# A change to a kernel

A Trainium2 kernel in Tile. Each change is traced through the code before it is run; then its result is given, and at the end why.

## The inputs

From the reference program:

~~~python
D_MODEL = 1024
BATCH = 1
SEQ = 1024
DEPTH = 2
POOL_WINDOWS = (2, 4, 8, 16)
POOL_GROUP = D_MODEL // 8
POOL_WIDTH = POOL_GROUP * len(POOL_WINDOWS)
SSM_D_INNER = D_MODEL
SSM_HEAD_DIM = 64
SSM_HEADS = SSM_D_INNER // SSM_HEAD_DIM
SSM_GROUPS = 2
SSM_STATE = 128
SSM_CONV = 4
SSM_CHUNK = 128
SSM_CONV_DIM = SSM_D_INNER + 2 * SSM_GROUPS * SSM_STATE
EVEN_IN = POOL_WIDTH + SSM_D_INNER + SSM_CONV_DIM + SSM_HEADS
EVEN_MIX = POOL_WIDTH + SSM_D_INNER
FOX_HEADS = 8
FOX_HEAD_DIM = 64
FOX_WIDTH = FOX_HEADS * FOX_HEAD_DIM
MLA_HEADS = 8
MLA_NOPE = 64
MLA_ROPE = 32
MLA_V = 64
MLA_Q_RANK = 512
MLA_KV_RANK = 256
ROPE_THETA = 10000.0
ODD_IN = 3 * FOX_WIDTH + FOX_HEADS + MLA_Q_RANK + MLA_KV_RANK + MLA_ROPE
ODD_MIX = FOX_WIDTH + MLA_HEADS * MLA_V
ATTN_BLOCK = 128
D_FF = -(-8 * D_MODEL // (3 * 256)) * 256
DEEPNORM_ALPHA = (2 * DEPTH) ** 0.25
DEEPNORM_BETA = (8 * DEPTH) ** -0.25
N_EVEN = (DEPTH + 1) // 2
N_ODD = DEPTH // 2
LN_EPS = 1e-5
RMS_EPS = 1e-6
~~~

The reference program's inputs, by name, type and shape:

~~~text
x: float32 [1, 1024, 1024]
even_w_in: float32 [1, 1024, 3088]
pool_w: float32 [1, 4, 128, 128]
pool_scale: float32 [1, 512]
conv_w: float32 [1, 4, 1536]
conv_b: float32 [1, 1536]
dt_bias: float32 [1, 16]
a_log: float32 [1, 16]
d_skip: float32 [1, 16]
ssm_norm_w: float32 [1, 1024]
even_w_out: float32 [1, 1536, 1024]
odd_w_in: float32 [1, 1024, 2344]
fgate_b: float32 [1, 8]
q_norm_w: float32 [1, 512]
w_uq: float32 [1, 512, 768]
kv_norm_w: float32 [1, 256]
w_ukv: float32 [1, 256, 1024]
odd_w_out: float32 [1, 1024, 1024]
ffn_w_gate: float32 [2, 1024, 2816]
ffn_w_up: float32 [2, 1024, 2816]
ffn_w_down: float32 [2, 2816, 1024]
ln_mix_g: float32 [2, 1024]
ln_mix_b: float32 [2, 1024]
ln_ffn_g: float32 [2, 1024]
ln_ffn_b: float32 [2, 1024]
~~~

## The kernel

This version passes the check below. Parts that the changes do not touch are left out, as marked.

~~~python
import math
from contextlib import ExitStack
import numpy as np
import concourse.bass as bass
import concourse.tile as tile
from concourse import mybir
from concourse._compat import with_exitstack
F32 = mybir.dt.float32
F32R = mybir.dt.float32r
BF16 = mybir.dt.bfloat16
AF = mybir.ActivationFunctionType
ALU = mybir.AluOpType
AX = mybir.AxisListType
PSUM = bass.MemoryType.PSUM
P = 128
T = 1024
D = 1024
KT = D // P
NT = T // P
D_FF = 2816
NFF = D_FF // P
POOL_WINDOWS = (2, 4, 8, 16)
ALPHA = 4.0 ** 0.25
LN_EPS = 1e-5
RMS_EPS = 1e-6
BIG_NEG = -3.0e38
NCH = T // P
V_CONVW, V_CONVB, V_NORMW, V_DSKIP, V_PSCALE, V_QN, V_KVN, V_DTB, V_FGB, V_ALOG, V_LN, V_N = (
    0, 48, 60, 68, 76, 80, 84, 86, 87, 88, 104, 152)
C_ID, C_TRI, C_TMASK, C_SEL, C_CNT, C_N = 0, 128, 256, 384, 416, 480
def run_all(gen):
    for _ in gen:
        pass
def weave(chain, fill, done):
    live = True
    def pull():
        nonlocal live
        if live:
            try:
                next(fill)
            except StopIteration:
                live = False
    for want in chain:
        if isinstance(want, str):
            while want not in done:
                assert live, want
                pull()
        else:
            for _ in range(want):
                pull()
    while live:
        pull()
class Trunk:
    def __init__(self, ctx, tc, ap):
        self.tc = tc
        self.nc = tc.nc
        self.ap = ap
        self.big = ctx.enter_context(tc.tile_pool(name="big", bufs=47))
        self.cst = ctx.enter_context(tc.tile_pool(name="cst", bufs=1))
        self.sm = ctx.enter_context(tc.tile_pool(name="sm", bufs=4))
        self.pp = ctx.enter_context(tc.tile_pool(name="pp", bufs=1, space=PSUM))
        self.uid = 0
        self.ahead = 1
        self.tail = 4
        self.dma_ahead = 2
        self.w_fox = (1, 1, 2, 2)
        self.lag_fox, self.lag_mla = 1, 1
        self.w_lat = (4, 4, 5, 5)
        self.w_mla = (1, 1, 1, 1)
        self.constants()
    def nm(self, s):
        self.uid += 1
        return f"{s}_{self.uid}"
    def slot(self, shape=(P, 1024), dt=F32, name="b"):
        return self.big.tile(list(shape), dt, tag="big", name=self.nm(name))
    def ps(self, tag, bufs):
        return self.pp.tile([P, 1024 if tag == "pa" else 512], F32, tag=tag, name=self.nm(tag), bufs=bufs)
    def pa(self):
        return self.ps("pa", 2)
    def pb(self):
        return self.ps("pb", 2)
    def pc(self, w):
        return self.ps(("pv", "pf")[w % 2], 1)
    def small(self, shape, tag, dt=F32, bufs=4):
        return self.sm.tile(list(shape), dt, tag=tag, name=self.nm(tag), bufs=bufs)
    def constants(self):
        nc, c = self.nc, self.cst
        self.con = c.tile([P, C_N], F32, name="con")
        nc.sync.dma_start(out=self.con, in_=self.ap["consts"])
        self.vec = c.tile([P, V_N], F32, name="vec")
        nc.scalar.dma_start(out=self.vec, in_=self.ap["vecs"])
        self.ident = self.con[:, C_ID:C_ID + P]
        self.tri = self.con[:, C_TRI:C_TRI + P]
        self.cnt = self.con[:, C_CNT:C_CNT + 64]
        self.idb = c.tile([P, P], BF16, name="idb")
        nc.vector.tensor_copy(out=self.idb, in_=self.ident)
        self.mskb = c.tile([P, P], BF16, name="mskb")
        nc.vector.tensor_scalar(out=self.mskb, in0=self.con[:, C_TMASK:C_TMASK + P],
                                scalar1=BIG_NEG, scalar2=None, op0=ALU.mult)
        self.zerob = c.tile([P, P], BF16, name="zerob")
        nc.vector.memset(self.zerob, 0.0)
        self.ones = c.tile([P, P], F32, name="ones")
        nc.vector.memset(self.ones, 1.0)
        self.sel = c.tile([P, 24], F32R, name="sel")
        nc.vector.tensor_copy(out=self.sel, in_=self.con[:, C_SEL:C_SEL + 24])
    def hi(self, out, in_, scale=None):
        if scale is None:
            self.nc.scalar.copy(out=out, in_=in_)
        else:
            self.nc.scalar.activation(out=out, in_=in_, func=AF.Copy if isinstance(scale, float) else AF.Identity,
                                      scale=scale)
    def lo(self, out, in_, hi, scale=None, eng=None):
        eng = eng or self.nc.vector
        if scale is None:
            eng.tensor_tensor(out=out, in0=in_, in1=hi.bitcast(F32), op=ALU.subtract)
        else:
            eng.scalar_tensor_tensor(out=out, in0=in_, scalar=scale, in1=hi.bitcast(F32),
                                     op0=ALU.mult, op1=ALU.subtract)
    def split(self, src, scale=None, eng=None, cols=1024, name="s"):
        h = self.slot((P, cols), F32R, name + "h")
        l = self.slot((P, cols), F32R, name + "l")
        self.hi(h, src, scale)
        self.lo(l, src, h, scale, eng)
        return h, l
    def load_raw(self, src, cols=1024, q=None, name="w"):
        raw = self.slot((P, cols), F32, name + "r")
        (q or self.nc.sync).dma_start(out=raw, in_=src)
        return raw
    def weight(self, src, cols=1024, eng=None, q=None, name="w"):
        raw = self.load_raw(src, cols, q, name)
        return self.split(raw, cols=cols, eng=eng, name=name)
    def mm3_y(self, out, pairs):
        n = len(pairs)
        mm = self.nc.tensor.matmul
        for i, (lh, ll, rh, rl) in enumerate(pairs):
            mm(out=out, lhsT=lh, rhs=rh, start=i == 0, stop=False)
            mm(out=out, lhsT=lh, rhs=rl, start=False, stop=False)
            mm(out=out, lhsT=ll, rhs=rh, start=False, stop=i == n - 1)
            if i % 4 == 3 or i == n - 1:
                yield
    def feat(self, w, xT, half, out):
        run_all(self.feat_y(w, xT, half, out))
    def feat_y(self, w, xT, half, out):
        wh, wl = (a.rearrange("p (k f) -> p k f", f=P) for a in w)
        s = slice(half * 512, half * 512 + 512)
        yield from self.mm3_y(out, [(wh[:, k], wl[:, k], xT[k][0][:, s], xT[k][1][:, s]) for k in range(len(xT))])
    def feat2_y(self, w, xT, ps):
        for h in range(2):
            yield from self.feat_y(w, xT, h, ps[:, h * 512:(h + 1) * 512])
    def tok_mm_y(self, t, lhs, ws, ps):
        ts = slice(t * P, (t + 1) * P)
        for h in range(2):
            s = slice(h * 512, h * 512 + 512)
            yield from self.mm3_y(ps[:, s], [(lhs[k][0][:, ts], lhs[k][1][:, ts], ws[k][0][:, s], ws[k][1][:, s])
                                             for k in range(len(lhs))])
    def tok_mm(self, t, lhs, ws):
        ps = self.pa()
        run_all(self.tok_mm_y(t, lhs, ws, ps))
        return ps
# ... lines 160 to 172 left out
    def ln_vecs(self, g, b):
        out = []
        for v in (g, b):
            s = self.slot(name="lnv")
            self.nc.gpsimd.dma_start(out=s, in_=v.partition_broadcast(P))
            out.append(s)
        return out
    def ln_stats(self, acc):
        nc = self.nc
        st = self.small((P, 2, 6), "bnst")
        for c in range(2):
            nc.vector.bn_stats(out=st[:, c, :], in_=acc[:, c * 512:(c + 1) * 512])
        mv = self.small((P, 2), "bnmv")
        nc.vector.bn_aggr(out=mv, in_=st)
        return mv, self.rsqrt_small(mv[:, 1:2], 1, LN_EPS)
    def make_xT(self, accs, half, xT, ln):
        nc = self.nc
        s = slice(half * 512, half * 512 + 512)
        for k in range(KT):
            ps = self.pb() if k % 2 else self.pc(k // 2)
            for j in range(4):
                nc.tensor.transpose(out=ps[:, j * P:(j + 1) * P],
                                    in_=accs[half * 4 + j][:, k * P:(k + 1) * P], identity=self.ident)
            raw = self.slot((P, 512), name="xr")
            c = V_LN + 16 * ln + k
            nc.scalar.activation(out=raw, in_=ps, func=AF.Identity, scale=self.vec[:, c:c + 1],
                                 bias=self.vec[:, c + 8:c + 9])
            self.hi(xT[k][0][:, s], raw)
            self.lo(xT[k][1][:, s], raw, xT[k][0][:, s], eng=nc.gpsimd if k % 2 else nc.vector)
    def new_xT(self):
        return [(self.slot(dt=F32R, name="xh"), self.slot(dt=F32R, name="xl")) for _ in range(KT)]
    def finish(self, accs, gb, evac, ln=None, store=None, nxt=None):
        nc = self.nc
        if ln is None:
            gb = self.ln_vecs(*gb)
            for t in range(NT):
                evac(t)
                acc = accs[t]
                mv, r = self.ln_stats(acc)
                nc.vector.scalar_tensor_tensor(out=acc, in0=acc, scalar=mv[:, 0:1], in1=gb[0],
                                               op0=ALU.subtract, op1=ALU.mult)
                nc.vector.scalar_tensor_tensor(out=acc, in0=acc, scalar=r, in1=gb[1], op0=ALU.mult, op1=ALU.add)
                nc.sync.dma_start(out=store[t * P:(t + 1) * P, :], in_=acc)
            return
        self.xT = xT = self.new_xT()
        for t in range(NT):
            evac(t)
            if t in (0, 2):
                next(nxt)
            acc = accs[t]
            mv, r = self.ln_stats(acc)
            nmr = self.small((P, 1), "nmr")
            nc.vector.scalar_tensor_tensor(out=nmr, in0=mv[:, 0:1], scalar=-1.0, in1=r, op0=ALU.mult, op1=ALU.mult)
            nc.scalar.activation(out=acc, in_=acc, func=AF.Identity, scale=r, bias=nmr)
            if t % 4 == 3:
                self.make_xT(accs, t // 4, xT, ln)
        def late():
            v = self.ln_vecs(*gb)
            for t in range(NT):
                nc.gpsimd.tensor_tensor(out=accs[t], in0=accs[t], in1=v[0], op=ALU.mult)
                nc.vector.tensor_tensor(out=accs[t], in0=accs[t], in1=v[1], op=ALU.add)
                if store is not None:
                    nc.gpsimd.dma_start(out=store[t * P:(t + 1) * P, :], in_=accs[t])
                yield 1
        self.late = late
    def ffn(self, l, accs, ln, store, nxt=None):
        nc, ap = self.nc, self.ap
        raw, wgu = {}, {}
        def load(j):
            if j < NFF:
                raw[j] = [self.load_raw(ap["ffn_w_gate"][l, j]), self.load_raw(ap["ffn_w_up"][l, j]),
                          self.load_raw(ap["ffn_w_down"][l, j * P:(j + 1) * P, :])]
        def split_gu(j):
            if j < NFF:
                wgu[j] = [self.split(raw[j][i], eng=nc.gpsimd, name="wgu") for i in range(2)]
        def gu(j):
            h = self.slot(name="h")
            for half in range(2):
                s = slice(half * 512, half * 512 + 512)
                pg = self.pb()
                self.feat(wgu[j][0], xT, half, pg)
                nc.scalar.activation(out=h[:, s], in_=pg, func=AF.Silu)
                pu = self.pc(half)
                self.feat(wgu[j][1], xT, half, pu)
                nc.vector.tensor_tensor(out=h[:, s], in0=h[:, s], in1=pu, op=ALU.mult)
            del wgu[j]
            return h
        first = [True]
        def down(grp, t):
            ps = self.tok_mm(t, [g[0] for g in grp], [g[1] for g in grp])
            if first[0]:
                nc.vector.scalar_tensor_tensor(out=accs[t], in0=accs[t], scalar=ALPHA, in1=ps,
                                               op0=ALU.mult, op1=ALU.add)
            else:
                nc.vector.tensor_tensor(out=accs[t], in0=accs[t], in1=ps, op=ALU.add)
        raw[0] = [self.load_raw(ap["ffn_w_gate"][l, 0]), self.load_raw(ap["ffn_w_up"][l, 0])]
        yield
        split_gu(0)
        yield
        xT = self.xT
        raw[0].append(self.load_raw(ap["ffn_w_down"][l, 0:P, :]))
        pend = []
        for j in range(NFF):
            load(j + 1)
            h = gu(j)
            if j == 0:
                run_all(self.late())
            if pend and j < NFF - self.tail + 1:
                for t in range(NT):
                    down(pend, t)
                first[0] = False
                pend = []
            split_gu(j + 1)
            pend.append((self.split(h, name="h"), self.split(raw.pop(j)[2], eng=nc.gpsimd, name="wd")))
        gb = (ap["ln_ffn_g"][l], ap["ln_ffn_b"][l])
        self.finish(accs, gb, lambda t: down(pend, t), ln, store, nxt)
    def log1p_exp(self, x, shape, sign):
        nc = self.nc
        ab, e, z = (self.small(shape, n, bufs=1) for n in ("sp_a", "sp_e", "sp_z"))
        nc.vector.scalar_tensor_tensor(out=ab, in0=x, scalar=-1.0, in1=x, op0=ALU.mult, op1=ALU.max)
        nc.scalar.activation(out=e, in_=ab, func=AF.Exp, scale=-1.0)
        nc.vector.tensor_scalar(out=z, in0=e, scalar1=2.0, scalar2=None, op0=ALU.add)
        nc.vector.reciprocal(out=z, in_=z)
        nc.vector.tensor_tensor(out=z, in0=z, in1=e, op=ALU.mult)
# ... lines 297 to 304 left out
    def tok_transpose(self, xb, n):
        nc = self.nc
        ps = self.pb()
        for c in range(NCH):
            nc.tensor.transpose(out=ps[:, c * n:(c + 1) * n], in_=xb[:, c * P:(c + 1) * P],
                                identity=self.ident[0:n, 0:n])
        x = self.small((P, NCH * n), "sp_x", bufs=1)
        nc.vector.tensor_copy(out=x, in_=ps[:, 0:NCH * n])
        return x
    def cum_rows(self, da, n, st=None):
# ... lines 315 to 322 left out
        for q in range(2):
            ps = self.pb()
            for c in range(4):
                nc.tensor.matmul(out=ps[0:32 + n, c * P:(c + 1) * P], lhsT=dup[:, 4 * q + c], rhs=self.tri,
                                 start=True, stop=True)
            s = slice(q * 512, q * 512 + 512)
            nc.scalar.copy(out=st[0:32, s], in_=ps[0:32])
            nc.scalar.copy(out=tmp[32:32 + n, s], in_=ps[32:32 + n])
            nc.vector.tensor_tensor(out=st[32:32 + n, s], in0=ps[32:32 + n], in1=tmp[32:32 + n, s].bitcast(F32),
                                    op=ALU.subtract)
        return st
    def preload(self, units, i, ws):
        raw, spl = ws
        while len(raw) < min(i + 1 + self.ahead + self.dma_ahead, len(units)):
            u = units[len(raw)]
            raw.append(self.load_raw(u[1], u[2], q=u[4] if len(u) > 4 else None) if u[1] is not None else None)
        while len(spl) < min(i + 1 + self.ahead, len(units)):
            n = len(spl)
            spl.append(self.split(raw[n], cols=units[n][2], eng=self.nc.gpsimd, name="w")
                       if raw[n] is not None else None)
            raw[n] = None
    def units_y(self, units, done, ws):
        for i, unit in enumerate(units):
            name, body = unit[0], unit[3]
            self.preload(units, i, ws)
            w, ws[1][i] = ws[1][i], None
            yield from body(w)
            done.add(name)
    def even(self, accs, scratch, nxt):
        nc, ap = self.nc, self.ap
        xT = []
        vec, con = self.vec, self.con
        R = 80
        st = {}
        c3 = lambda a: a.rearrange("p (c l) -> p c l", l=P)
        def dt_evac(ps):
            xb = self.slot(name="xb")[0:16]
            nc.scalar.activation(out=xb, in_=ps[0:16], func=AF.Identity, bias=vec[0:16, V_DTB:V_DTB + 1])
            st["xb"] = xb
        def dt_chain():
            x = self.tok_transpose(st.pop("xb"), 16)
            v3 = lambda a: a.rearrange("p (c h) -> p c h", h=16)
            dt = self.cst.tile([P, P], F32, name="dt")
            sp = self.log1p_exp(x, (P, P), 1)
            nc.vector.tensor_copy(out=dt, in_=sp)
            ea = self.cst.tile([P, 16], F32, name="ea")
# ... lines 369 to 376 left out
            acs = self.cst.tile([P, P], F32, name="acs")
            cdec = self.cst.tile([P, P], F32, name="cdec")
            dec = self.cst.tile([P, P], F32, name="dec")
# ... lines 380 to 385 left out
        def u_body(g):
            def body(w):
                ps = self.pa()
                yield from self.feat2_y(w, xT, ps)
                u_rest(g, ps)
            return body
# ... lines 392 to 408 left out
        def conv_body(dst, key, ci):
            def body(w):
                ps = self.pa()
                yield from self.feat2_y(w, xT, ps)
                y = self.slot(name="cv")
                cw = vec[:, V_CONVW + 4 * ci:V_CONVW + 4 * ci + 4]
                nc.scalar.activation(out=y, in_=ps, func=AF.Identity, scale=cw[:, 3:4],
                                     bias=vec[:, V_CONVB + ci:V_CONVB + ci + 1])
                for sh in (1, 2, 3):
                    nc.vector.scalar_tensor_tensor(out=y[:, sh:], in0=ps[:, :T - sh], scalar=cw[:, 3 - sh:4 - sh],
                                                   in1=y[:, sh:], op0=ALU.mult, op1=ALU.add)
                nc.scalar.activation(out=y, in_=y, func=AF.Silu)
                dst[key] = y
            return body
        def z_body(t):
            def body(w):
                ps = self.pa()
                yield from self.feat2_y(w, xT, ps)
                zt[t] = self.slot(name="z")
                nc.scalar.activation(out=zt[t], in_=ps, func=AF.Silu)
            return body
        wt = ap["even_wt"]
        units = [(f"u{g}", wt[g], 1024, u_body(g)) for g in range(1, 4)]
# ... lines 432 to 436 left out
        done = set()
        wo = ap["even_w_out"]
        def y_split(t):
            return self.split(ys.pop(t), scale=vec[:, V_NORMW + t:V_NORMW + t + 1], name="y")
        s1 = ([], [])
        def s1_body(i):
            def body(w):
                s1[0].append(y_split(i))
                s1[1].append(w)
                return iter(())
            return body
        def s1_mm(t):
            def body(w):
                ps = self.pa()
                yield from self.tok_mm_y(t, s1[0], s1[1], ps)
                accs.append(self.slot(name="acc"))
                nc.scalar.copy(out=accs[t], in_=ps)
            return body
        units += [(f"s{i}", wo[(4 + i) * P:(5 + i) * P, :], 1024, s1_body(i)) for i in range(4)]
        units += [(f"S{t}", None, 0, s1_mm(t)) for t in range(NT)]
        def first():
            w2 = [self.weight(ap["even_wdt"], q=nc.scalar), self.weight(wt[0])]
            for i in range(KT):
                xT.append(self.weight(ap["xT"][i * P:(i + 1) * P, :], q=(nc.sync, nc.scalar)[i % 2], name="x"))
            self.preload(units, 0, wpre)
            pss = [self.pa(), self.pa()]
            mm = nc.tensor.matmul
            for k in range(KT):
                for j in range(2):
                    wh, wl = (c3(a)[:, k] for a in w2[j])
                    for h in range(2):
                        s = slice(h * 512, h * 512 + 512)
                        o = pss[j][:, s]
                        mm(out=o, lhsT=wh, rhs=xT[k][0][:, s], start=k == 0, stop=False)
                        mm(out=o, lhsT=wh, rhs=xT[k][1][:, s], start=False, stop=False)
                        mm(out=o, lhsT=wl, rhs=xT[k][0][:, s], start=False, stop=k == KT - 1)
            dt_evac(pss[0])
            u_rest(0, pss[1])
        wpre = ([], [])
        def filler():
            first()
            yield from self.units_y(units, done, wpre)
        def bcast(cols, s, w):
            ps = self.pc(w)
            nc.tensor.matmul(out=ps, lhsT=cols, rhs=st["acr"][0:48, s], start=True, stop=True)
            return ps
        def prep_group(g):
            Bt, cbT = c3(self.slot(name="Bt")), c3(self.slot(name="cbT"))
            for q in range(2):
# ... lines 486 to 490 left out
                for c in range(4):
                    cs = slice((q * 4 + c) * P, (q * 4 + c + 1) * P)
                    nc.tensor.matmul(out=ps2[:, c * P:(c + 1) * P], lhsT=B[g][:, cs], rhs=C[g][:, cs],
                                     start=True, stop=True)
                nc.scalar.copy(out=Bt[:, q * 4:q * 4 + 4], in_=c3(ps))
                nc.vector.tensor_tensor(out=cbT[:, q * 4:q * 4 + 4], in0=c3(ps2),
                                        in1=self.tri.unsqueeze(1).to_broadcast([P, 4, P]), op=ALU.mult)
            return Bt, cbT
        def chain():
            yield "u1"
            yield from dt_chain()
            dtk, acs, dec, cdec = st["dt"], st["acs"], st["dec"], st["cdec"]
            v4 = lambda a: a.rearrange("p c (h n) -> p c h n", n=64)
            for g in range(2):
                yield f"C{g}"
                yield 2
                Bt, cbT = prep_group(g)
                for t in range(4 * g, 4 * g + 4):
                    h0 = 2 * t
                    yield f"x{t}"
                    xdt, xe, H = (c3(self.slot(name=n)) for n in ("xdt", "xe", "H"))
                    def xstep(q):
                        ps = self.pb()
                        c4 = slice(4 * q, 4 * q + 4)
                        for c in range(4):
                            nc.tensor.transpose(out=ps[:, c * P:(c + 1) * P],
                                                in_=xs[t][:, (4 * q + c) * P:(4 * q + c + 1) * P], identity=self.ident)
                        nc.vector.tensor_tensor(out=v4(xdt[:, c4]), in0=v4(c3(ps)),
                                                in1=dtk[:, c4, h0:h0 + 2].unsqueeze(3).to_broadcast([P, 4, 2, 64]),
                                                op=ALU.mult)
                        nc.gpsimd.tensor_tensor(out=v4(xe[:, c4]), in0=v4(xdt[:, c4]),
                                                in1=dec[:, c4, h0:h0 + 2].unsqueeze(3)
                                                .to_broadcast([P, 4, 2, 64]), op=ALU.mult)
                    M = []
                    def lstep(e):
                        h = 2 * t + e
                        L = self.slot(name="L")
                        l3 = c3(L)
                        for q in range(2):
                            ps = bcast(self.sel[0:48, h:h + 1].to_broadcast([48, P]),
                                       slice(q * 512, q * 512 + 512), q)
                            nc.vector.tensor_tensor(out=l3[:, q * 4:q * 4 + 4], in0=c3(ps),
# ... lines 533 to 562 left out
                    E = self.slot(name="E")
# ... lines 564 to 581 left out
                    for q in range(2):
                        ps = self.pc(q)
                        for c in range(4 * q, 4 * q + 4):
                            for e in range(2):
                                nc.tensor.matmul(out=ps[64 * e:64 * e + 64, (c % 4) * P:(c % 4 + 1) * P],
                                                 lhsT=xdt[:, c, 64 * e:64 * e + 64], rhs=M[e][:, c, :],
                                                 start=True, stop=True)
                        s = slice(q * 512, q * 512 + 512)
                        nc.vector.scalar_tensor_tensor(out=y[:, s], in0=y[:, s],
                                                       scalar=vec[:, V_DSKIP + t:V_DSKIP + t + 1], in1=ps,
                                                       op0=ALU.mult, op1=ALU.add)
                    nc.gpsimd.tensor_tensor(out=y[:, P:], in0=y[:, P:], in1=E[:, P:], op=ALU.add)
                    yield f"z{t}"
                    nc.vector.tensor_tensor(out=y, in0=y, in1=zt.pop(t), op=ALU.mult)
                    sq = self.slot(name="sq")
                    nc.scalar.activation(out=sq, in_=y, func=AF.Square)
                    if t == 0:
                        st["ssum"] = sq
                    else:
                        nc.gpsimd.tensor_tensor(out=st["ssum"], in0=st["ssum"], in1=sq, op=ALU.add)
                    ys[t] = y
        weave(chain(), filler(), done)
        raw = [self.load_raw(wo[k * P:(k + 1) * P, :]) for k in range(8, 12)]
        ws, yl = [], []
        for i in range(4):
            yl.append(y_split(4 + i))
            ws.append(self.split(raw[i], eng=nc.gpsimd, name="wo"))
        pool_y = []
        def pool_map(g):
            df = self.slot(name="df")
            nc.sync.dma_start(out=df, in_=scratch[g * P:(g + 1) * P, :])
            pw = self.small((P, P), "pw", bufs=2)
            nc.sync.dma_start(out=pw, in_=ap["pool_w"][g])
            h, l = self.slot(dt=F32R, name="ph"), self.slot(dt=F32R, name="pl")
            for q in range(2):
                s = slice(q * 512, q * 512 + 512)
                ps = self.pb()
                nc.tensor.matmul(out=ps, lhsT=pw, rhs=df[:, s], start=True, stop=True)
                sc = vec[:, V_PSCALE + g:V_PSCALE + g + 1]
                self.hi(h[:, s], ps, sc)
                self.lo(l[:, s], ps, h[:, s], sc)
            pool_y.append((h, l))
        ps = self.pc(0)
        for t in range(NT):
            nc.tensor.matmul(out=ps[:, 2 * t:2 * t + 2], lhsT=st["ssum"][:, t * P:(t + 1) * P], rhs=self.ones[:, 0:2],
                             start=True, stop=True)
        r = self.rsqrt_small(ps[:, 0:16], 16, RMS_EPS, 1.0 / D)
        for t in range(NT):
# ... lines 630 to 636 left out
            if t == 0:
                raw = [self.load_raw(wo[k * P:(k + 1) * P, :]) for k in range(4)]
            if t == 3:
                ws2 = [self.split(x, eng=nc.gpsimd, name="wo") for x in raw]
            if 2 <= t < 6:
                pool_map(t - 2)
        ws = ws2
        gb = (ap["ln_mix_g"][0], ap["ln_mix_b"][0])
        def last(t):
            ps = self.tok_mm(t, pool_y, ws)
            nc.vector.tensor_tensor(out=accs[t], in0=accs[t], in1=ps, op=ALU.add)
        self.finish(accs, gb, last, 0, None, nxt)
    def odd(self, accs, store, spill, nxt):
        nc, ap = self.nc, self.ap
        vec = self.vec
        SC_F = 0.125
        SC_M = 96.0 ** -0.5
        st = {}
        done = set()
        xT = []
        c3 = lambda a: a.rearrange("p (c l) -> p c l", l=P)
        def halves(w, src, evac):
            for h in range(2):
                ps = self.pc(1)
                yield from self.feat_y(w, src, h, ps)
                evac(ps, slice(h * 512, h * 512 + 512))
        def misc_body(w):
            kra, krb = self.slot(name="kra"), self.slot(name="krb")
            xb = self.slot(name="xb")[0:8]
            def evac(ps, s):
                nc.scalar.activation(out=xb[:, s], in_=ps[0:8], func=AF.Identity, bias=vec[0:8, V_FGB:V_FGB + 1])
                nc.vector.tensor_tensor(out=kra[64:96, s], in0=ps[64:96], in1=rope[64:96, s], op=ALU.mult)
                nc.vector.tensor_tensor(out=krb[64:96, s], in0=ps[96:128], in1=rope[96:128, s], op=ALU.mult)
            yield from halves(w, xT, evac)
            nc.gpsimd.tensor_tensor(out=kra[64:96], in0=kra[64:96], in1=krb[64:96], op=ALU.add)
            nc.vector.tensor_copy(out=krh, in_=kra[64:96])
            self.lo(krl, kra[64:96], krh, eng=nc.gpsimd)
            st["xb"] = xb
        def f_chain():
# ... lines 676 to 678 left out
            ps = self.pb()
            nc.tensor.matmul(out=ps[:, 0:64], lhsT=self.ones, rhs=lf, start=True, stop=True)
            pre = self.small((1, 64), "pre", bufs=1)
            nc.vector.tensor_copy(out=pre, in_=ps[0:1, 0:64])
# ... lines 683 to 686 left out
            st["fr"] = self.cum_rows(lf.rearrange("p (c h) -> p c h", h=8), 8, mix)
        def v_tiles(dst, vT, rows, nh, tag):
            w = 64 * nh
            per = 512 // w
            for q in range(NT // per):
                ps = self.pb()
                for c in range(per):
                    b = q * per + c
                    nc.tensor.transpose(out=ps[:, c * w:(c + 1) * w], in_=vT[rows, b * P:(b + 1) * P],
                                        identity=self.ident[rows, rows])
                for e in range(nh):
                    src = ps.rearrange("p (c e n) -> p c e n", e=nh, n=64)[:, :, e]
                    d = c3(dst[e])[:, q * per:(q + 1) * per]
                    self.hi(d[:, :, 0:64], src)
                    self.lo(d[:, :, 64:128], src, d[:, :, 0:64])
        def fox_units(p):
            def q_body(w):
                qs = [self.slot(dt=F32R, name="qs") for _ in range(2)]
                def evac(ps, s):
                    for e in range(2):
                        r = slice(64 * e, 64 * e + 64)
                        o = slice(64 - 64 * e, 128 - 64 * e)
                        self.hi(qs[e][r, s], ps[r], SC_F)
                        self.lo(qs[e][o, s], ps[r], qs[e][r, s], SC_F)
                yield from halves(w, xT, evac)
                st["q", p] = qs
            def k_body(w):
                kh = [self.slot(dt=F32R, name="kh") for _ in range(2)]
                kl = self.slot(dt=F32R, name="kl")
                def evac(ps, s):
                    for e in range(2):
                        r = slice(64 * e, 64 * e + 64)
                        o = slice(64 - 64 * e, 128 - 64 * e)
                        self.hi(kh[e][r, s], ps[r])
                        self.lo(kl[r, s], ps[r], kh[e][r, s])
                        nc.vector.tensor_copy(out=kh[e][o, s], in_=kh[e][r, s])
                yield from halves(w, xT, evac)
                st["k", p] = kh, kl
            def v_body(w):
                vT = self.slot(name="vT")
                vv = [self.slot(dt=F32R, name="vv") for _ in range(2)]
                yield from halves(w, xT, lambda ps, s: nc.scalar.copy(out=vT[:, s], in_=ps))
                v_tiles(vv, vT, slice(0, P), 2, "v")
                st["v", p] = vv
            wt = ap["odd_wt"]
            return [(f"q{p}", wt[p], 1024, q_body), (f"k{p}", wt[4 + p], 1024, k_body),
                    (f"v{p}", wt[8 + p], 1024, v_body)]
        cq, ckv = [], []
        def latent_units(base, n, wcol, width, out, name):
            raw = []
            lst = {}
            def mk(i):
                def body(w):
                    r = self.slot(name="craw")
                    sq = self.slot(name="sq")
                    def evac(ps, s):
                        nc.vector.tensor_copy(out=r[:, s], in_=ps)
                        nc.scalar.activation(out=sq[:, s], in_=ps, func=AF.Square)
                    yield from halves(w, xT, evac)
                    raw.append(r)
                    if i == 0:
                        lst["ss"] = sq
                    else:
                        nc.gpsimd.tensor_tensor(out=lst["ss"], in0=lst["ss"], in1=sq, op=ALU.add)
                    if i == n - 1:
                        yield from norm()
                return body
            def norm():
                ss = lst["ss"]
                ps = self.pb()
                for t in range(NT):
                    nc.tensor.matmul(out=ps[:, 2 * t:2 * t + 2], lhsT=ss[:, t * P:(t + 1) * P], rhs=self.ones[:, 0:2],
                                     start=True, stop=True)
                r = self.rsqrt_small(ps[:, 0:16], 16, RMS_EPS, 1.0 / width)
                yield
                rb = self.slot(name="rb")
                for q in range(2):
                    ps = self.pb()
                    for c in range(4):
                        t = 4 * q + c
                        nc.tensor.matmul(out=ps[:, c * P:(c + 1) * P], lhsT=r[:, 2 * t:2 * t + 1].to_broadcast([P, P]),
                                         rhs=self.ident, start=True, stop=True)
                    nc.scalar.copy(out=rb[:, q * 512:q * 512 + 512], in_=ps)
                yield
                for i in range(n):
                    nc.vector.tensor_tensor(out=raw[i], in0=raw[i], in1=rb, op=ALU.mult)
                    out.append(self.split(raw[i], scale=vec[:, wcol + i:wcol + i + 1], name="lat"))
                    yield
            return [(f"{name}{i}", ap["odd_wt"][base + i], 1024, mk(i)) for i in range(n)]
        kbuf = []
        def mla_units(h):
            def q_body(w):
                qr = self.slot(name="qr")
                qh, ql = self.slot(dt=F32R, name="qh"), self.slot(dt=F32R, name="ql")
                def evac(ps, s):
                    nc.scalar.mul(qr[0:64, s], ps[0:64], SC_M)
                    nc.vector.scalar_tensor_tensor(out=qr[64:128, s], in0=ps[64:128], scalar=SC_M,
                                                   in1=rope[64:128, s], op0=ALU.mult, op1=ALU.mult)
                yield from halves(w, cq, evac)
                self.hi(qh, qr)
                self.lo(ql, qr, qh)
                st["mq", h] = (qh, ql)
            def kv_body(w):
                if h < 3:
                    kbuf.append((self.slot(dt=F32R, name="kh"), self.slot(dt=F32R, name="kl")))
                    for r in (64, 96):
                        nc.vector.tensor_copy(out=kbuf[h][0][r:r + 32], in_=krh)
                        nc.vector.tensor_copy(out=kbuf[h][1][r:r + 32], in_=krl)
                kh, kl = kbuf[h % 3]
                vT = self.slot(name="vT")
                vv = [self.slot(dt=F32R, name="vv")]
                def evac(ps, s):
                    self.hi(kh[0:64, s], ps[0:64])
                    self.lo(kl[0:64, s], ps[0:64], kh[0:64, s])
                    nc.scalar.copy(out=vT[64:128, s], in_=ps[64:128])
                yield from halves(w, ckv, evac)
                v_tiles(vv, vT, slice(64, 128), 1, "m")
                st["mkv", h] = (kh, kl, vv[0])
            def body(w):
                yield from q_body([a[:, 0:512] for a in w])
                yield from kv_body([a[:, 512:768] for a in w])
            return [(f"mkv{h}", ap["w_u"][h], 768, body)]
        units = [("misc", ap["odd_wm"], 1024, misc_body)]
        for p in range(4):
            units += fox_units(p)
        units += latent_units(12, 4, V_QN, 512, cq, "cq") + latent_units(16, 2, V_KVN, 256, ckv, "ckv")
        for h in range(8):
            units += mla_units(h)
        wo = ap["odd_w_out"]
        g0 = ([], [])
        def g0_body(w):
            g0[len(g0[0]) > len(g0[1])].append(w)
            return iter(())
        def g0_mm(t):
            def body(w):
                a = self.slot(name="acc")
                nc.sync.dma_start(out=a, in_=store[t * P:(t + 1) * P, :])
                ts = slice(t * P, (t + 1) * P)
                for h in range(2):
                    s = slice(h * 512, h * 512 + 512)
                    ps = self.pc(h)
                    yield from self.mm3_y(ps, [(g0[0][k][0][:, ts], g0[0][k][1][:, ts], g0[1][k][0][:, s],
                                                g0[1][k][1][:, s]) for k in range(4)])
                    nc.vector.scalar_tensor_tensor(out=a[:, s], in0=a[:, s], scalar=ALPHA, in1=ps,
                                                   op0=ALU.mult, op1=ALU.add)
                accs.append(a)
            return body
        for i in range(4):
            units += [(f"o{i}", spill[i * P:(i + 1) * P, :], 1024, g0_body, nc.scalar),
                      (f"w{i}", wo[i * P:(i + 1) * P, :], 1024, g0_body)]
        units += [(f"G{t}", None, 0, g0_mm(t)) for t in range(NT)]
        ws = ([], [])
        for i in range(2):
            ws[0].append(self.load_raw(units[i][1]))
        yield
        for i in range(2):
            ws[1].append(self.split(ws[0][i], eng=nc.gpsimd, name="w"))
        yield
        xT.extend(self.xT)
        late = self.late
        rope = self.slot(name="rope")
        nc.scalar.dma_start(out=rope[64:128], in_=ap["rope"])
        mix = self.slot(dt=F32R, name="mix")
        krh, krl = mix[64:96], mix[96:128]
        def filler():
            yield from self.units_y(units, done, ws)
        def qk(pairs, u):
            out = []
            for i in (2 * u, 2 * u + 1):
                nk = (i + 1) * P
                ps = self.pa()
                if nk <= 512:
                    off, parts = 0, [(0, nk)]
                else:
                    off, parts = 512 - nk // 2, [(0, nk // 2), (nk // 2, nk)]
                S = ps[:, off:off + nk]
                qs = slice(i * P, (i + 1) * P)
                for a, b in parts:
                    for x, (l, r) in enumerate(pairs):
                        nc.tensor.matmul(out=S[:, a:b], lhsT=l[:, qs], rhs=r[:, a:b], start=x == 0,
                                         stop=x == len(pairs) - 1)
                        if x == 0 and b == nk:
                            nc.tensor.matmul(out=S[:, nk - P:nk], lhsT=self.idb, rhs=self.mskb, start=False,
                                             stop=False)
                out.append(S)
            return out
# ... lines 873 to 895 left out
        def pv(prob, vv, u, ot, e):
# ... lines 897 to 923 left out
            tmp = self.small((64, 256), "otmp", bufs=2)
            nc.scalar.copy(out=tmp, in_=po[64:128, 0:256])
            nc.vector.tensor_tensor(out=ot[0][64 * e:64 * e + 64, u * 256:(u + 1) * 256], in0=po[0:64, 0:256],
                                    in1=tmp, op=ALU.add)
            if e == 1 and u == NT // 2 - 1:
                nc.scalar.dma_start(out=spill[ot[1] * P:(ot[1] + 1) * P, :], in_=ot[0])
        def bias_row(h):
            nF = self.slot(name="nF")
            for q in range(2):
                s = slice(q * 512, q * 512 + 512)
                ps = self.pb()
                nc.tensor.matmul(out=ps, lhsT=self.sel[0:40, 16 + h:17 + h].to_broadcast([40, P]),
                                 rhs=st["fr"][0:40, s], start=True, stop=True)
                nc.scalar.copy(out=nF[:, s], in_=ps)
            return nF
        def heads():
            nxt = bias_row(0)
            for p in range(4):
                yield f"v{p}"
                ot = (self.slot(name="ot"), p)
                qs, kk, vv = (st.pop((n, p)) for n in "qkv")
                for e in range(2):
                    h = 2 * p + e
                    nF = nxt
                    r = slice(64 * e, 64 * e + 64)
                    yield ([(qs[e], kk[0][e]), (qs[e][r], kk[1][r])], nF, vv[e], ot, e)
                    nxt = bias_row(h + 1) if h < 7 else None
            for h in range(8):
                yield f"mkv{h}"
                if h % 2 == 0:
                    ot = (self.slot(name="ot"), 4 + h // 2)
                (qh, ql), (kh, kl, vv) = st.pop(("mq", h)), st.pop(("mkv", h))
                yield ([(qh, kh), (ql, kh), (qh, kl)], None, vv, ot, h % 2)
        def chain():
            yield "misc"
            yield 2
            yield from f_chain()
            yield from late()
            pend = []
            n = 0
            for hd in heads():
                if isinstance(hd, str):
                    yield hd
                    continue
                pairs, nF, vv, ot, e = hd
                for u in range(NT // 2):
                    prob = softmax(qk(pairs, u), nF)
                    pend.append((prob, vv, u, ot, e))
                    if len(pend) > (self.lag_fox if n < 8 else self.lag_mla):
                        pv(*pend.pop(0))
                    yield (self.w_fox if n < 6 else self.w_lat if n < 8 else self.w_mla)[u]
                n += 1
            for x in pend:
                pv(*x)
        weave(chain(), filler(), done)
        raw = []
# ... lines 980 to 982 left out
        os_, ws = [], []
# ... lines 984 to 987 left out
        def last(t):
            ps = self.tok_mm(t, os_, ws)
            nc.vector.tensor_tensor(out=accs[t], in0=accs[t], in1=ps, op=ALU.add)
        self.finish(accs, gb, last, 2, None, nxt)
@with_exitstack
def tile_trunk(ctx, tc, ap, out):
    k = Trunk(ctx, tc, ap)
    nc = k.nc
    accs = []
    dram = ctx.enter_context(tc.tile_pool(name="dram", bufs=1, space=bass.MemoryType.DRAM))
    store = dram.tile([T, D], F32, name="store")
    scratch = dram.tile([4 * P, T], F32, name="scratch")
    spill = dram.tile([D, T], F32, name="spill")
# ... lines 1001 to 1007 left out
    run_all(f1)
def consts():
    c = np.zeros((P, C_N), np.float32)
    i = np.arange(P)
# ... lines 1012 to 1023 left out
def rope_table():
    f = np.power(np.float32(10000.0), -np.arange(16, dtype=np.float32) / np.float32(16))
    a = (np.arange(T, dtype=np.float32)[None, :] * f[:, None]).astype(np.float64)
    c, s = np.cos(a), np.sin(a)
    return np.concatenate([c, c, -s, s]).astype(np.float32)
def prepare(i):
    i = {n: np.asarray(a) for n, a in i.items()}
    wt = lambda w: np.ascontiguousarray(
        w.reshape(w.shape[0] // P, P, w.shape[1] // P, P).transpose(2, 1, 0, 3).reshape(w.shape[1] // P, P, -1))
# ... lines 1033 to 1077 left out
def kernel(**inputs):
    import concourse.bacc as bacc
    from concourse.bass_utils import run_bass_kernel_spmd
    arrays = {f"in_{n}_dram": a for n, a in prepare(inputs).items()}
    nc = bacc.Bacc("TRN2", target_bir_lowering=False, num_devices=1)
    ap = {n[3:-5]: nc.dram_tensor(n, a.shape, mybir.dt.from_np(a.dtype), kind="ExternalInput").ap()
          for n, a in arrays.items()}
    out = nc.dram_tensor("out_0_dram", (T, D), F32, kind="ExternalOutput").ap()
    with tile.TileContext(nc) as tc:
        tile_trunk(tc, ap, out)
    r = run_bass_kernel_spmd(nc, [arrays], core_ids=[0])
    return r.results[0]["out_0_dram"].reshape(1, T, D)
~~~

## The check

Each version is built for the chip and then run in the instruction-level simulator with its race detector on. The run must end, and the outputs must be finite and agree with the reference within bounds. A version can fail by a data race, a semaphore race, a deadlock, NaN or inf, wrong values, a read of memory that it has not written, or a refusal by the build. The simulator fills memory that was never written with NaN and refuses most reads of bytes that still belong to an earlier tile. Tile gives a tile its slot at its first write; tiles of one tag take their slots in the order in which the code first writes them, while other ready work may be reordered; a deadlock over slots is found when the kernel is built.

## Change 1, to the kernel above

~~~diff
--- before.py
+++ after.py
@@ -61,6 +61,7 @@
         self.pp = ctx.enter_context(tc.tile_pool(name="pp", bufs=1, space=PSUM))
         self.uid = 0
         self.ahead = 1
+        self.xlag = 2
         self.tail = 4
         self.dma_ahead = 2
         self.w_fox = (1, 1, 2, 2)
@@ -86,22 +87,24 @@
     def constants(self):
         nc, c = self.nc, self.cst
         self.con = c.tile([P, C_N], F32, name="con")
-        nc.sync.dma_start(out=self.con, in_=self.ap["consts"])
+        nc.gpsimd.dma_start(out=self.con, in_=self.ap["consts"])
         self.vec = c.tile([P, V_N], F32, name="vec")
-        nc.scalar.dma_start(out=self.vec, in_=self.ap["vecs"])
+        nc.gpsimd.dma_start(out=self.vec, in_=self.ap["vecs"])
         self.ident = self.con[:, C_ID:C_ID + P]
         self.tri = self.con[:, C_TRI:C_TRI + P]
         self.cnt = self.con[:, C_CNT:C_CNT + 64]
         self.idb = c.tile([P, P], BF16, name="idb")
+        self.mskb = c.tile([P, P], BF16, name="mskb")
+        self.zerob = c.tile([P, P], BF16, name="zerob")
+        self.ones = c.tile([P, P], F32, name="ones")
+        self.sel = c.tile([P, 24], F32R, name="sel")
+    def derive(self):
+        nc = self.nc
         nc.vector.tensor_copy(out=self.idb, in_=self.ident)
-        self.mskb = c.tile([P, P], BF16, name="mskb")
         nc.vector.tensor_scalar(out=self.mskb, in0=self.con[:, C_TMASK:C_TMASK + P],
                                 scalar1=BIG_NEG, scalar2=None, op0=ALU.mult)
-        self.zerob = c.tile([P, P], BF16, name="zerob")
         nc.vector.memset(self.zerob, 0.0)
-        self.ones = c.tile([P, P], F32, name="ones")
         nc.vector.memset(self.ones, 1.0)
-        self.sel = c.tile([P, 24], F32R, name="sel")
         nc.vector.tensor_copy(out=self.sel, in_=self.con[:, C_SEL:C_SEL + 24])
     def hi(self, out, in_, scale=None):
         if scale is None:
@@ -224,15 +227,17 @@
             nmr = self.small((P, 1), "nmr")
             nc.vector.scalar_tensor_tensor(out=nmr, in0=mv[:, 0:1], scalar=-1.0, in1=r, op0=ALU.mult, op1=ALU.mult)
             nc.scalar.activation(out=acc, in_=acc, func=AF.Identity, scale=r, bias=nmr)
+            if t == 7:
+                next(nxt)
             if t % 4 == 3:
                 self.make_xT(accs, t // 4, xT, ln)
         def late():
             v = self.ln_vecs(*gb)
             for t in range(NT):
-                nc.gpsimd.tensor_tensor(out=accs[t], in0=accs[t], in1=v[0], op=ALU.mult)
+                nc.vector.tensor_tensor(out=accs[t], in0=accs[t], in1=v[0], op=ALU.mult)
                 nc.vector.tensor_tensor(out=accs[t], in0=accs[t], in1=v[1], op=ALU.add)
                 if store is not None:
-                    nc.gpsimd.dma_start(out=store[t * P:(t + 1) * P, :], in_=accs[t])
+                    nc.sync.dma_start(out=store[t * P:(t + 1) * P, :], in_=accs[t])
                 yield 1
         self.late = late
     def ffn(self, l, accs, ln, store, nxt=None):
@@ -255,8 +260,8 @@
                 pu = self.pc(half)
                 self.feat(wgu[j][1], xT, half, pu)
                 nc.vector.tensor_tensor(out=h[:, s], in0=h[:, s], in1=pu, op=ALU.mult)
+                yield h
             del wgu[j]
-            return h
         first = [True]
         def down(grp, t):
             ps = self.tok_mm(t, [g[0] for g in grp], [g[1] for g in grp])
@@ -270,11 +275,15 @@
         split_gu(0)
         yield
         xT = self.xT
+        g = gu(0)
+        next(g)
+        yield
         raw[0].append(self.load_raw(ap["ffn_w_down"][l, 0:P, :]))
         pend = []
         for j in range(NFF):
             load(j + 1)
-            h = gu(j)
+            for h in (gu(j) if j else g):
+                pass
             if j == 0:
                 run_all(self.late())
             if pend and j < NFF - self.tail + 1:
@@ -341,8 +350,10 @@
             spl.append(self.split(raw[n], cols=units[n][2], eng=self.nc.gpsimd, name="w")
                        if raw[n] is not None else None)
             raw[n] = None
-    def units_y(self, units, done, ws):
+    def units_y(self, units, done, ws, first=0):
         for i, unit in enumerate(units):
+            if i < first:
+                continue
             name, body = unit[0], unit[3]
             self.preload(units, i, ws)
             w, ws[1][i] = ws[1][i], None
@@ -454,10 +465,20 @@
             return body
         units += [(f"s{i}", wo[(4 + i) * P:(5 + i) * P, :], 1024, s1_body(i)) for i in range(4)]
         units += [(f"S{t}", None, 0, s1_mm(t)) for t in range(NT)]
+        s2 = ([], [])
+        def s2_body(i):
+            def body(w):
+                s2[1].append(w)
+                return iter(())
+            return body
+        units += [(f"r{i}", wo[(8 + i) * P:(9 + i) * P, :], 1024, s2_body(i)) for i in range(4)]
         def first():
-            w2 = [self.weight(ap["even_wdt"], q=nc.scalar), self.weight(wt[0])]
+            w2 = [self.weight(ap["even_wdt"], q=nc.scalar)]
             for i in range(KT):
+                if i == 1:
+                    w2.append(self.weight(wt[0], q=nc.scalar))
                 xT.append(self.weight(ap["xT"][i * P:(i + 1) * P, :], q=(nc.sync, nc.scalar)[i % 2], name="x"))
+            self.derive()
             self.preload(units, 0, wpre)
             pss = [self.pa(), self.pa()]
             mm = nc.tensor.matmul
@@ -508,6 +529,7 @@
                 for t in range(4 * g, 4 * g + 4):
                     h0 = 2 * t
                     yield f"x{t}"
+                    yield self.xlag
                     xdt, xe, H = (c3(self.slot(name=n)) for n in ("xdt", "xe", "H"))
                     def xstep(q):
                         ps = self.pb()
@@ -601,11 +623,8 @@
                         nc.gpsimd.tensor_tensor(out=st["ssum"], in0=st["ssum"], in1=sq, op=ALU.add)
                     ys[t] = y
         weave(chain(), filler(), done)
-        raw = [self.load_raw(wo[k * P:(k + 1) * P, :]) for k in range(8, 12)]
-        ws, yl = [], []
-        for i in range(4):
-            yl.append(y_split(4 + i))
-            ws.append(self.split(raw[i], eng=nc.gpsimd, name="wo"))
+        ws = s2[1]
+        yl = [y_split(4 + i) for i in range(4)]
         pool_y = []
         def pool_map(g):
             df = self.slot(name="df")
@@ -843,13 +862,21 @@
             ws[1].append(self.split(ws[0][i], eng=nc.gpsimd, name="w"))
         yield
         xT.extend(self.xT)
-        late = self.late
         rope = self.slot(name="rope")
         nc.scalar.dma_start(out=rope[64:128], in_=ap["rope"])
         mix = self.slot(dt=F32R, name="mix")
         krh, krl = mix[64:96], mix[96:128]
+        lead = [units[i][3](ws[1][i]) for i in range(2)]
+        for g in lead:
+            next(g)
+            next(g)
+        yield
+        late = self.late
         def filler():
-            yield from self.units_y(units, done, ws)
+            for g, u in zip(lead, units):
+                yield from g
+                done.add(u[0])
+            yield from self.units_y(units, done, ws, 2)
         def qk(pairs, u):
             out = []
             for i in (2 * u, 2 * u + 1):
~~~

### Trace

1. Hunks in order.
 - `__init__`: new `xlag = 2`.
 - `constants`: both loads move to the gpsimd queue; the five derived `cst` tiles are only declared there and are written in the new `derive()`.
 - `finish`: a third `next(nxt)` at t = 7, before `make_xT(accs, 1, xT, ln)`.
 - `late`: the multiply goes from gpsimd to vector, the store DMA from gpsimd to sync.
 - `ffn`: `gu` becomes a generator yielding after each half; half 0 of j = 0 is issued before a new third `yield`.
 - `units_y`: a `first` argument skips units.
 - `even`: four units `r0..r3` carry the `wo` rows 8..11; `wt[0]` is loaded on the scalar queue after x tile 0; `self.derive()` is called in `first()`; `yield self.xlag` per t; the old load and split block goes.
 - `odd`: `lead` starts units 0 and 1 (misc, q0), two `next` calls each, then yields; the filler resumes them. Tags touched: PSUM "pf" (bufs 1) and "big".

2. `derive()`. Do readers of `idb`, `mskb`, `zerob`, `ones`, `sel` come earlier in code? The call stands in `first()` after the x weights, and the matmuls of `first()` use only weights and xT. `dt_evac` uses `vec`, which a DMA wrote in `constants`. `sel` and `ones` are printed in use only in the chain, after "u1", and later. `self.derive()` precedes all of these.

3. `late`. All operands are SBUF F32 and vector may write them. The sync DMA into `store` is read back in `g0_mm` through the same dram tile, and Tile tracks that dependency whichever queue is used. Nothing is wrong here.

4. `ffn` lead. At t = 7, the third `next` runs `xT = self.xT`, set before the t loop in `finish`, then `next(g)`.
 - Half 0: `pg = self.pb()`, the `feat` call, Silu into h; `pu = self.pc(0)`, `feat`, and the multiply that reads `pu`; then `yield h`.
 - Both PSUM tiles are fully read before the yield, so no later code reads them.
 - Only columns 0:512 of xT are read, which `make_xT(accs, 0, ...)` wrote at t = 3.
 - On resumption `for h in (gu(j) if j else g)` gets the second half's yield, and h is the whole tile. For j ≥ 1 there are two yields of the same h. `wgu[0]` is deleted at exhaustion. Closed by the evacuation standing before `yield h`.

5. `even`. `r0..r3` append w to `s2[1]`; `ws = s2[1]` is read after `weave` has exhausted the filler, so four pairs exist, with the rows 8..11 that the old block loaded. `yield self.xlag` pulls two more steps per t. Could `s1_body` pop `ys[i]` too soon? The unit order at lines 432 to 436 and several yields of the chain are left out, so this cannot be counted; likewise the "big" occupancy with eight more slots. It stays open and carries no verdict.

6. `odd`, indices. `xT.extend(self.xT)` now runs in the third `next`, where `self.xT` is the object `finish` just made. `late = self.late` stands after the new yield, when `finish` has set `self.late`. `units_y(..., 2)` first calls `preload(units, 2, ws)` with two raw and two split entries present, so indexes agree.

7. How far does each `next` in `lead` go? `halves` takes `ps = self.pc(1)`, which is `("pv", "pf")[1]`, tag "pf", one buffer. `feat_y` runs `mm3_y` over 8 pairs, with yields at i = 3 and i = 7. Two `next` calls therefore issue all 24 matmuls of half 0 and stop at the second yield. The line after it, `evac(ps, slice(...))`, has not run. This differs from step 4.
 - misc: tile A in "pf", written, not evacuated.
 - q0: tile B in "pf", written, not evacuated; its first write stands in code before the read of A.

8. Is that alone a cycle? B's slot needs A's release, and A's release needs A's `evac`. That code comes later, but other ready work may be reordered, so a scheduler could hoist the evac if its own outputs had slots. What do those need?
 - misc `evac` first writes `xb`, `kra`, `krb`, all from `self.slot(...)`, tag "big".
 - The next code after the third `next` is `make_xT(accs, 1, xT, ln)`, before the filler resumes misc.

9. `make_xT` for half 1, by hand: `ps = self.pb() if k % 2 else self.pc(k // 2)`.
 - k = 0: `pc(0)`, "pv"; raw `xr` first written in "big".
 - k = 1: `pb`.
 - k = 2: `pc(1)`, "pf": tile C, behind A and B. Then `raw = self.slot((P, 512), name="xr")` is written by the activation that reads C.
 - k = 4: "pv"; k = 6: "pf" again, tile D, with another `xr`.
 So in the order of "big" first writes, the `xr` of k = 2 comes before `xb`, `kra` and `krb`.

10. Chain of waits:
 - `xb` may not take a "big" slot before `xr` of k = 2, since tiles of one tag are first written in code order.
 - `xr` of k = 2 needs the transposes into C.
 - C needs the single "pf" slot, so A and B must be released.
 - A's release needs all its accessors, among them the `activation(out=xb[:, s], in_=ps[0:8], ...)` of misc.
 - That activation needs `xb`. The circle closes, however many of the 47 "big" slots are free.

11. A second circle through B: `qs` is first written in q0's `evac`, in code after misc's second half and after `krh` is first written into `mix` (tag "big"). `krh` needs `kra` with columns 512:1024, hence half 1 of xT, hence C, hence B released, hence q0's `evac`.

12. Could A's evac have been issued by other code earlier? Only `lead` and the filler hold these generators; the filler's `yield from g` runs in `weave`, after the whole `finish` that contains `make_xT`. `tile_trunk` is left out, but `finish` calls `next(nxt)` in its own loop and `odd` is written with matching yields (load, split, lead), so the order stands. Even if the third step ran outside `finish`, A and B would remain together in one buffer, and the circle of step 11 would lose only its xT link.

13. Weighing. The constants, `late` and the FFN lead close. The xlag and slot counts of `even` rest on unseen lines. The "pf" circle in `odd` depends on no timing: a one-buffer PSUM tile stays unread while later code needs that buffer, and its reader's destination is queued behind that code in "big". The forecast is that the build's slot allocation finds a deadlock before any simulation.

Verdict before the run: it deadlocks (chance of passing: 5 in 100).

### Result

The version deadlocked.

~~~text
DeadlockException: Deadlock detected!
Tile pf_1184_8211 (needed by I-8212, InstMatmult from kernel.py::139) is waiting for a slot of tag 'pf' of pool 'pp' (bufs=1); all of that tag's slots are held by pf_1181_8184.
Tile pb_1199_8299 (needed by I-8300, InstMatmult from kernel.py::197) is waiting for a slot of tag 'pb' of pool 'pp' (bufs=2); all of that tag's slots are held by pb_1191_8263, pb_1195_8281.
If the tiles on a line above must be live at the same time, raise bufs= for their tag or give some of them another tag.
  line 1113, in kernel: with tile.TileContext(nc) as tc:
~~~

## Trying a fix

Steps 7 to 10 found it: `pf_1181_8184` is misc's tile A, and `pf_1184_8211` is q0's tile B. On the second line, `pb_1199_8299`, `pb_1191_8263` and `pb_1195_8281` are `make_xT`'s k = 7, 3 and 5. Each lead unit must evacuate half 0 before pausing.

~~~diff
--- before.py
+++ after.py
@@ -680,4 +680,6 @@
                 yield from self.feat_y(w, src, h, ps)
                 evac(ps, slice(h * 512, h * 512 + 512))
+                if h == 0 and not done:
+                    yield
         def misc_body(w):
             kra, krb = self.slot(name="kra"), self.slot(name="krb")
@@ -869,4 +871,5 @@
         lead = [units[i][3](ws[1][i]) for i in range(2)]
         for g in lead:
+            next(g)
             next(g)
             next(g)
~~~

The third `next` evacuates half 0 and stops before half 1, whose columns of `xT` are still unwritten. A is read before B is written, and B before `make_xT` takes "pf". `done` is empty only for these two units there, so later units keep their pace. The new early writers are `xb`, `kra`, `krb` and two `qs`: with `xT`, `accs`, weights and `rope`, about 34 of 47 slots. Later occupancy, partly unprinted, remains the risk. Chance of passing: 83 in 100.

The patched version passed the check.

The run confirms that the added `yield` after `evac` and the third `next(g)` remove the deadlock; the patched version was not run on a chip. The patch cures the fault and keeps the early half 0 of misc and q0; it gives up nothing of the change. "Must evacuate" is stronger than the run shows: putting both lead tiles in an existing tag that `make_xT` does not use, such as "pa", was not tried. A new tag would not fit, because "pa", "pb", "pv" and "pf" already take all eight PSUM banks. The count of 34 slots is an estimate that the run does not print.

## Why change 1 failed

The rule that decides is the one stated with the check: tiles of one tag are first written in code order. It applies to "big" as well as to "pf", so free "big" slots do not help a reader whose output comes later in code. The message prints no "big" line; that link is inferred from the rule. Before the change only the filler drove `halves`, so each `evac` stood in code before the next `pc(1)` of `halves`, and no `make_xT` came between a tile and its `evac`.

On a chip. The build stops while the instructions are being ordered, so no program exists and nothing reaches a chip.

The trace in hindsight. The forecast of a deadlock was right, and steps 7 to 10 decided it. Step 10's "big" link is supported by the "pb" tiles that stayed held: the `xr` tiles of k = 3 and k = 5 are first written after that of k = 2. Step 11's second circle, through `qs` and `krh`, is not named by the message; the patched version lacks it, because q0's half 0 is evacuated before its lead stops. Step 5 left `xlag` and the slot count of `even` open; the patched version keeps both as the change wrote them and passed, so neither fails this check. Step 12 rested in part on left-out lines of `tile_trunk`.

To carry over. When a generator is started early and paused, find the exact yield where it stops: a tile still unread there holds its buffer, and the build deadlocks when the tile's reader has to wait behind code that needs that buffer.
